# A change to a kernel

A Trainium2 kernel in raw Bass. Each change is traced through the code before it is run; then its result is given, and at the end why.

## The inputs

From the reference program:

~~~python
D_MODEL = 1024
BATCH = 1
SEQ = 1024
DEPTH = 1
HEAD_DIM = 64
N_Q_HEADS = 8
N_KV_HEADS = 2
GQ = N_Q_HEADS // N_KV_HEADS
WINDOW = 128
BLOCK = 128
ROPE_THETA = 10000.0
D_A = N_Q_HEADS * HEAD_DIM
D_KV = N_KV_HEADS * HEAD_DIM
CHUNK = 128
N_GROUPS = 4
D_B = D_MODEL // 2
GROUP_W = D_B // N_GROUPS
EPS = 1e-6
NEG = -1e30
SPLIT_SIZES = [D_A, D_KV, D_KV, D_A,
               D_B, D_B, D_B,
               2 * D_MODEL]
SPLIT_IDX = [int(s) for s in np.cumsum(SPLIT_SIZES)[:-1]]
D_IN = int(sum(SPLIT_SIZES))
DEPTH_2 = 2
PLE_DIM = 256
N_MIXERS = 2
GLA_HEADS = 4
GLA_KEY_DIM = D_MODEL // 2
GLA_VAL_DIM = D_MODEL
GLA_DK = GLA_KEY_DIM // GLA_HEADS
GLA_DV = GLA_VAL_DIM // GLA_HEADS
GLA_GATE_RANK = 16
GLA_GATE_NORMALIZER = 16.0
GLA_CHUNK = 64
GLA_IN = 2 * GLA_KEY_DIM + 2 * GLA_VAL_DIM + GLA_GATE_RANK
FOX_HEADS = 16
FOX_WIDTH = D_MODEL
FOX_HD = FOX_WIDTH // FOX_HEADS
FOX_BLOCK = 128
FOX_IN = 4 * FOX_WIDTH + FOX_HEADS
N_GLA = (DEPTH_2 + 1) // 2
def setup_inputs(seed=0):
    out = dict(first_inputs(seed))
    for name, value in second_inputs(seed + 1).items():
        if name != "x":
            out[name + "_2"] = value
    return out
def setup_inputs(seed=0):
    import zlib
    import numpy as np
    out = dict(_drawn_inputs(seed))
    spreads = {}
    factors = {'g_post': 2.891,
     'sinks': 8.0,
     'ln_v_g': 7.106,
     'ln_v_b': 8.0,
     'norm_mixer_2': 2.978,
     'gla_b_a_2': 2.836,
     'gla_o_norm_2': 6.101,
     'fox_q_norm_2': 8.0,
     'fox_k_norm_2': 8.0,
     'ple_norm_2': 8.0,
     'final_norm_2': 2.728}
    for name, (base, spread) in spreads.items():
        noise = np.random.default_rng([zlib.crc32(name.encode()), seed]).standard_normal(out[name].shape)
        drawn = base * np.exp(spread * noise) if base else spread * noise
        out[name] = __import__('jax').numpy.asarray(drawn.astype(out[name].dtype))
    for name, factor in factors.items():
        out[name] = (out[name] * factor).astype(out[name].dtype)
    return out
~~~

## The kernel

This version passes the check below. Parts that the changes do not touch are left out, as marked.

~~~python
from contextlib import ExitStack
import numpy as np
import concourse.bass as bass
from concourse import mybir
F32 = mybir.dt.float32
F32R = mybir.dt.float32r
I32 = mybir.dt.int32
ALU = mybir.AluOpType
ACT = mybir.ActivationFunctionType
AX = mybir.AxisListType
P = 128
D = 1024
S = 1024
KC = D // P
NB = S // P
HALF = 512
EPS = 1e-6
NEG = -1e30
SWA_HEADS, SWA_KV, HD = 8, 2, 64
GROUPS = 4
GLA_HEADS, GLA_RANK = 4, 16
# ... lines 22 to 42 left out
ROW = {"sinks": (0, 8), "ln_g": (8, 512), "ln_b": (520, 512), "b_s": (1032, 512), "b_a": (1544, 512)}
# ... lines 44 to 47 left out
def build(nc, xT, pT, pos, cols, rows, mats, w_ada, w_tiles, ws_t, w_a2, ple_w, outT):
# ... lines 49 to 51 left out
    def sb(name, shape, at, dt=F32):
# ... lines 53 to 98 left out
    VSH = sb("VSH", [P, 2, 2, P], 184, F32R)
    VSL = sb("VSL", [P, 2, 2, P], 186, F32R)
    PR = sb("PR", [P, 2, 4, 2 * P], 188)
    PTH = sb("PTH", [P, 2, 4 * P], 196, F32R)
    PTL = sb("PTL", [P, 2, 4 * P], 200, F32R)
    SIG = sb("SIG", [P, 2, S], 80)
    NMAX = sb("NMAX", [P, 2, 4], 204)
    NM = sb("NM", [P, 2, 4], 204.0625)
    DEN = sb("DEN", [P, 2, 4], 204.125)
# ... lines 108 to 114 left out
    VNH = sb("VNH", [P, 2, HALF], 164, F32R)
    VNL = sb("VNL", [P, 2, HALF], 168, F32R)
    WSF = sb("WSF", [P, GROUPS, P], 172)
    WSH = sb("WSH", [P, GROUPS, P], 176, F32R)
    WSL = sb("WSL", [P, GROUPS, P], 178, F32R)
# ... lines 120 to 132 left out
    psG = ctx.enter_context(nc.psum_tensor("psG", [P, 4, HALF], F32))
    psA = ctx.enter_context(nc.psum_tensor("psA", [P, 4, HALF], F32))
# ... lines 135 to 138 left out
    def mat(name):
        return MATS[:, MAT[name], :]
    def col(name, j=0):
        return COLS[:, COL[name][0] + j:COL[name][0] + j + 1]
# ... lines 143 to 218 left out
    def sp_inputs(sp):
        sp.dma_start(COLS[:, :], cols).then_inc(consts_loaded, 16)
        sp.dma_start(MATS[:, :, :], mats).then_inc(consts_loaded, 16)
        sp.dma_start(SINK[:, :], rows[:, 0:8].to_broadcast([P, 8])).then_inc(consts_loaded, 16)
        sp.dma_start(POSI[:, :], pos.to_broadcast([P, S])).then_inc(pos_loaded, 16)
# ... lines 224 to 237 left out
    def pool_stream(pool):
        def cut(t, turn, i, first=False):
# ... lines 240 to 243 left out
            nc.gpsimd.tensor_scalar(WH[:, i, :], RAW[:, i % RAW_SLOTS, :], 1.0, 0.0, ALU.mult, ALU.add).then_inc(w_high, 1)
# ... lines 245 to 251 left out
    def three(out, wh, wl, xh, xl, start, stop):
        first = nc.tensor.matmul(out, wh, xh, start=start, stop=False)
        nc.tensor.matmul(out, wh, xl, start=False, stop=False)
        return first, nc.tensor.matmul(out, wl, xh, start=False, stop=stop)
# ... lines 256 to 289 left out
    def gemm_slices(pe, t, u, slot, b, fill=None, begins=0, free=True):
        mark = Begin(1)
        order = [(h, c) for h in range(2) for c in range(KC)] if fill is None else [(h, c) for c in range(KC) for h in range(2)]
        def cut(h, c):
# ... lines 294 to 371 left out
    def pe_swa(pe):
        def body(it, first, last=False):
            for i in range(4):
# ... lines 375 to 405 left out
                for hf in range(2):
                    _, l = three(psA[:, 2, :], VSH[:, i // 2, hf, :], VSL[:, i // 2, hf, :], PTH[:, hf, :], PTL[:, hf, :], hf == 0, hf == 1)
# ... lines 408 to 440 left out
    def pe_spatial(pe, j):
        if j == 0:
            pe.wait_ge(ws_ready, 1)
        for n in (2 * j, 2 * j + 1):
# ... lines 445 to 447 left out
            for g in range(GROUPS):
                gs = slice(g * P, (g + 1) * P)
                _, l = three(psA[:, n % 2, gs], VNH[:, n % 2, gs], VNL[:, n % 2, gs], WSH[:, g, :], WSL[:, g, :], True, True)
# ... lines 451 to 471 left out
    def act_fill(act, f, src, ready, j, shift=None):
# ... lines 473 to 475 left out
        else:
            nc.scalar.activation(AH[:, j, :], src, ACT.Identity, bias=shift).then_inc(a_high, 1)
# ... lines 478 to 489 left out
    def act_root(act, k):
# ... lines 491 to 495 left out
        nc.scalar.activation(RC[:, :], sums, ACT.Sqrt, bias=col("eps"), scale=1.0 / D).then_inc(rms_ready, 1)
# ... lines 497 to 499 left out
    def act_block1_in(act):
        act.wait_ge(consts_loaded, 48)
        nc.scalar.activation(CACT[:, :], COLS[:, COL["c"][0]:COL["c"][0] + KC], ACT.Silu).then_inc(cact_ready, 1)
        nc.scalar.activation(IDR[:, :], mat("ident"), ACT.Copy).then_inc(r_ready, 1)
# ... lines 504 to 510 left out
        nc.scalar.activation(COS[:, :], ABSR[:, :], ACT.Sin, bias=col("half_pi"), scale=-1.0).then_inc(rope_ready, 1)
        nc.scalar.activation(SIN[:, :], RED[:, :], ACT.Sin, scale=col("rope_sign")).then_inc(rope_ready, 1)
# ... lines 513 to 521 left out
    def act_swa(act):
        def cut(n, b):
            for r in range(2):
                hs = slice(64 * r, 64 * r + 64)
                nc.scalar.activation(QX[hs, b, r, :, :], Q[hs, :, bass.ds(n * P, P)], ACT.Copy)
            nc.scalar.activation(VSH[:, b, :, :], V[:, bass.ds(n, 2), :], ACT.Copy)
            for r in range(2):
                hs = slice(64 * r, 64 * r + 64)
# ... lines 530 to 532 left out
        def body(it, first, last=False):
            for i in range(4):
# ... lines 535 to 542 left out
                for j in range(4):
                    nc.scalar.activation(PR[:, i % 2, j, :], psA[:, j // 2, (j % 2) * 256:(j % 2 + 1) * 256], ACT.Exp,
                                         bias=NM[:, i % 2, j:j + 1], accum_out=DEN[:, i % 2, j:j + 1])
# ... lines 546 to 572 left out
    def act_sgu(act):
# ... lines 574 to 576 left out
        for name, dst in (("ln_g", LNG[:, :]), ("ln_b", LNB[:, :]), ("b_s", BSB[:, :, :].rearrange("p g f -> p (g f)"))):
            at, n = ROW[name]
            act.dma_start(dst, rows[:, at:at + n].to_broadcast([P, n])).then_inc(sgu_loaded, 16)
        for v in range(4):
            act.wait_ge(psum_full, U_VB + v + 1)
            nb, cs = slice(4 * (v % 2), 4 * (v % 2) + 4), slice(v // 2 * 2 * P, (v // 2 + 1) * 2 * P)
            nc.scalar.activation(GV[:, nb, cs], unit((U_VB + v) % 2).rearrange("p (n f) -> p n f", n=4), ACT.Gelu).then_inc(psum_free, 1)
        act.wait_ge(ln_stats, 1)
        nc.scalar.activation(RSTD[:, :], MV[:, :, 1], ACT.Sqrt, bias=col("eps")).then_inc(ln_root, 1)
# ... lines 586 to 683 left out
    def dve_rs(dve, k):
# ... lines 685 to 688 left out
        nc.vector.reciprocal(RC[:, :], RC[:, :]).then_inc(rc_ready, 1)
    def dve_norm_fill(dve, k, n_fill, f, gain, shift=None):
# ... lines 691 to 700 left out
        for j in range(KC):
            if j >= 2:
                dve.wait_ge(a_ready, KC * f + j - 1)
            nc.vector.scalar_tensor_tensor(TN[:, j % 2, :], X[:, j, :], gain(j), pair(0), ALU.mult, ALU.mult).then_inc(tn_ready, 1)
# ... lines 705 to 719 left out
    def dve_block1_in(dve):
# ... lines 721 to 728 left out
        nc.vector.scalar_tensor_tensor(GS[:, :], ADA[:, 8:16], 1.0, COLS[:, g0:g0 + KC], ALU.add, ALU.mult).then_inc(ada_ready, 1)
# ... lines 730 to 744 left out
        nc.vector.tensor_tensor(GG[:, :], ADA[:, 16:24], COLS[:, g0:g0 + KC], ALU.mult).then_inc(ada_ready, 1)
    SWA_STEPS = 4
    def dve_swa(dve):
        def cut(n, b):
            dve.wait_ge(qs_high, n + 1)
            for r in range(2):
                hs, to = slice(64 * r, 64 * r + 64), slice(64 * (1 - r), 64 * (1 - r) + 64)
                nc.vector.tensor_tensor(QX[to, b, r, :, :], Q[hs, :, bass.ds(n * P, P)], QX[hs, b, r, :, :].bitcast(F32), ALU.subtract)
            nc.vector.tensor_tensor(VSL[:, b, :, :], V[:, bass.ds(n, 2), :], VSH[:, b, :, :].bitcast(F32), ALU.subtract)
            for r in range(2):
                hs = slice(64 * r, 64 * r + 64)
                l = nc.vector.tensor_tensor(SKB[hs, b, r, :], K[hs, bass.ds(n * P, 2 * P)], SKA[hs, b, r, :].bitcast(F32), ALU.subtract)
            l.then_inc(qs_ready, 1)
        def body(it, last=False):
            for i in range(4):
# ... lines 760 to 765 left out
                if r == 1 and not (last and i == 3):
                    cut(n + 1, (i // 2 + 1) % 2)
                dve.wait_ge(exp_done, u + 1)
                link(nc.vector.tensor_tensor(DENS[:, b, :], DEN[:, b, :], ESUM[:, b, :], ALU.add))
                link(nc.vector.reciprocal(RDEN[:, b, :], DENS[:, b, :]))
                nc.vector.tensor_tensor(PR[:, b, :, :], PR[:, b, :, :], RDEN[:, b, :].unsqueeze(2).to_broadcast([P, 4, 2 * P]),
                                        ALU.mult).then_inc(prob_ready, 1)
# ... lines 773 to 778 left out
        cut(0, 0)
# ... lines 780 to 789 left out
    def dve_gate(dve, g, y, u):
        dve.wait_ge(psum_free, u + 1)
        nc.vector.tensor_tensor(Y[:, y, :], Y[:, y, :], GU[:, g % 2, :], ALU.mult).then_inc(y_gated, 1)
    def dve_sgu(dve):
        dve.wait_ge(sgu_loaded, 64)
        nc.vector.tensor_tensor(WSF[:, :, :], WSF[:, :, :], mat("causal_w").unsqueeze(1).to_broadcast([P, GROUPS, P]),
                                ALU.mult).then_inc(ws_masked, 1)
# ... lines 797 to 807 left out
        link(nc.vector.reciprocal(RSTD[:, :], RSTD[:, :]))
        def normalise(n):
            t = LNT[:, n % 2, :]
            link(nc.vector.tensor_scalar(t, GV[:, n, :], MV[:, n, 0:1], RSTD[:, n:n + 1], ALU.subtract, ALU.mult))
            link(nc.vector.tensor_tensor(t, t, LNG[:, :], ALU.mult))
# ... lines 813 to 839 left out
    def dve_merge(dve):
        dve.wait_ge(y_gated, 12)
        dve_low(1, KC - 1, Y[:, KC - 1, :])
        def merge(it, b, ahead=0):
# ... lines 844 to 846 left out
            nc.vector.tensor_tensor(GA[:, b, :], unit(0), GA[:, b, :], ALU.mult).then_inc(psum_free, 1)
# ... lines 848 to 850 left out
            nc.vector.tensor_tensor(MB[:, b, :], unit(1), GB[:, b, :], ALU.mult).then_inc(psum_free, 1)
            dve.wait_ge(psum_free, j * 2 + (U_PJ + 2))
            nc.vector.tensor_tensor(Y[:, bass.ds(j, 1), :].rearrange("p a f -> p (a f)"), GA[:, b, :], MB[:, b, :],
# ... lines 854 to 861 left out
    def dve_block1_out(dve):
# ... lines 863 to 873 left out
        for j in range(KC):
            if j >= 2:
                dve.wait_ge(x_upd, j - 1)
            link(nc.vector.scalar_tensor_tensor(TN[:, j % 2, :], Y[:, j, :], GG[:, j:j + 1], pair(0), ALU.mult, ALU.mult))
# ... lines 878 to 881 left out
    DK, DV = P, 2 * P
    HALF_BLOCK = P // 2
    N_ST = NB - 1
    GRP = 2 * P
    QIH, QIL = sb("QIH", [P, S], 144, F32R), sb("QIL", [P, S], 148, F32R)
    KIH, KIL = sb("KIH", [P, S], 152, F32R), sb("KIL", [P, S], 156, F32R)
    GVH, GVL = sb("GVH", [P, NB, DV], 160, F32R), sb("GVL", [P, NB, DV], 168, F32R)
# ... lines 889 to 892 left out
    KTH, KTL = sb("KTH", [P, NB, DK], 188, F32R), sb("KTL", [P, NB, DK], 192, F32R)
# ... lines 894 to 898 left out
    STH, STL = sb("STH", [P, 2, DV], 211, F32R), sb("STL", [P, 2, DV], 213, F32R)
# ... lines 900 to 906 left out
    PH, PL = sb("PH", [P, 2, S], 64, F32R), sb("PL", [P, 2, S], 72, F32R)
    PWH, PWL = sb("PWH", [P, 2, S], 80, F32R), sb("PWL", [P, 2, S], 88, F32R)
# ... lines 909 to 977 left out
    def pe_gla_turn(pe, h, g):
        pe.wait_ge(on_ready, h * 4 + (g + 1))
        for d in range(2):
            for b in range(2):
                at = d * GRP + b * P
                l = nc.tensor.transpose(psA[:, 2 + g % 2, at:at + P], OT[:, b, d * P:(d + 1) * P], mat("ident"))
        l.then_inc(ot_full, 1)
    def pe_gla_head(pe, h):
        u, t = gla_units(h), T_GLA + 6 * h
        more = h + 1 < GLA_HEADS
# ... lines 988 to 990 left out
        for n in range(NB):
            l = nc.tensor.matmul(psA[:, n // 4, (n % 4) * P:(n % 4 + 1) * P], LAH[:, n, :], mat("decay_sum"), start=True, stop=True)
# ... lines 993 to 1000 left out
        for n in range(NB):
            l = nc.tensor.transpose(psA[:, 2 + n // 4, (n % 4) * P:(n % 4 + 1) * P], KF[:, n * P:(n + 1) * P], mat("ident"))
# ... lines 1003 to 1005 left out
        for n in range(NB):
            bs = slice(n * P, (n + 1) * P)
            _, l = three(psA[:, n // 4, (n % 4) * P:(n % 4 + 1) * P], KIH[:, bs], KIL[:, bs], QIH[:, bs], QIL[:, bs], True, True)
        l.then_inc(at_full, 1)
        if more:
# ... lines 1011 to 1013 left out
        if more:
# ... lines 1015 to 1019 left out
        def fill(n):
            for _ in range(n):
                if queue:
                    queue.pop(0)()
        if not more:
            fill(GLA_AHEAD_LAST)
        def kv(n):
            if n >= 2:
                pe.wait_ge(st_upd, h * N_ST + (n - 1))
            _, l = three(psA[:, n % 2, 0:DV], KTH[:, n, :], KTL[:, n, :], GVH[:, n, :], GVL[:, n, :], True, True)
# ... lines 1030 to 1038 left out
        fills, turn_fills = (GLA_FILL, GLA_FILL_TURN) if more else (GLA_FILL_LAST, GLA_FILL_TURN_LAST)
        for n in range(NB):
# ... lines 1041 to 1044 left out
            if n % 2 == 0:
                if n >= 4:
                    pe.wait_ge(og_read, h * 4 + (n // 2 - 1))
                for m in (n, n + 1):
                    bs = slice(m * P, (m + 1) * P)
                    three(out(m), ATH[:, bs], ATL[:, bs], GVH[:, m, :], GVL[:, m, :], m == n, False)
# ... lines 1051 to 1054 left out
            if n:
                pe.wait_ge(st_ready, h * N_ST + n)
                bs = slice(n * P, (n + 1) * P)
                _, l = three(out(n), QIH[:, bs], QIL[:, bs], STH[:, (n - 1) % 2, :], STL[:, (n - 1) % 2, :], False, n % 2 == 1)
# ... lines 1059 to 1062 left out
        if not more:
# ... lines 1064 to 1067 left out
    def act_gla_in(act):
# ... lines 1069 to 1073 left out
        at, n = ROW["b_a"]
        act.dma_start(WA2[GLA_RANK:GLA_RANK + 1, :], rows[:, at:at + n]).then_inc(wa_loaded, 16)
# ... lines 1076 to 1082 left out
    def act_gla_logits(act, h):
# ... lines 1084 to 1086 left out
        nc.scalar.activation(EX[:, :], EX[:, :], ACT.Ln, bias=mat("ones")[:, 0:1]).then_inc(la_log, 1)
    def act_gla_head(act, h):
        u = gla_units(h)
        more = h + 1 < GLA_HEADS
# ... lines 1091 to 1105 left out
        if more:
# ... lines 1107 to 1113 left out
        def norm(g):
# ... lines 1115 to 1119 left out
            nc.scalar.activation(RTO[:, 2 * g:2 * g + 2], SSO[:, 2 * g:2 * g + 2], ACT.Sqrt, bias=col("eps"), scale=1.0 / DV).then_inc(os_ready, 1)
# ... lines 1121 to 1123 left out
        for n in range(N_ST):
# ... lines 1125 to 1130 left out
            if n == (3 if more else 2):
                gate(1)
            for j in GLA_CUT.get(n, ()) if not more else ():
                act_fill(act, 4, Y[:, j, :], (og_read, 4 * (j // 2) + 4), j)
        norm(3)
        if not more:
# ... lines 1137 to 1150 left out
    def dve_gla_out(dve, h, g):
# ... lines 1152 to 1154 left out
        for d in range(2):
            y = Y[:, 2 * h + d, g * GRP:(g + 1) * GRP]
            l = nc.vector.scalar_tensor_tensor(y, psA[:, 2 + g % 2, d * GRP:(d + 1) * GRP], col("o_gain", d), y, ALU.mult, ALU.mult)
        l.then_inc(og_read, 1)
    def dve_gla_head(dve, h):
        u = gla_units(h)
        more = h + 1 < GLA_HEADS
# ... lines 1162 to 1165 left out
        link(nc.vector.tensor_scalar(MID[:, :], cum[:, :, HALF_BLOCK - 1], 1.0, None, ALU.mult))
        link(nc.vector.tensor_tensor(FD[:, :], cum[:, 0:N_ST, P - 1], MID[:, 0:N_ST], ALU.subtract))
        nc.vector.tensor_tensor(FD[:, :], FD[:, :], MID[:, 1:NB], ALU.add)
        nc.vector.tensor_tensor(DC[:, :].rearrange("p (n t) -> p n t", t=P), cum, MID[:, :].unsqueeze(2).to_broadcast([P, NB, P]),
# ... lines 1170 to 1173 left out
        nc.vector.scalar_tensor_tensor(QF[:, :], buf("q"), DK ** -0.5, QF[:, :], ALU.mult, ALU.mult).then_inc(psum_free, 1)
# ... lines 1175 to 1177 left out
        nc.vector.tensor_tensor(KF[:, :], buf("k"), KF[:, :], ALU.mult).then_inc(psum_free, 1)
# ... lines 1179 to 1191 left out
        nc.vector.tensor_tensor(ATF[:, :].rearrange("p (n f) -> p n f", f=P), ATF[:, :].rearrange("p (n f) -> p n f", f=P),
                                mat("causal_sum").unsqueeze(1).to_broadcast([P, NB, P]), ALU.mult).then_inc(atf_ready, 1)
        dve.wait_ge(ath_ready, h + 1)
        nc.vector.tensor_tensor(ATL[:, :], ATF[:, :], ATH[:, :].bitcast(F32), ALU.subtract).then_inc(at_ready, 1)
        if more:
            dve_gla_logits(dve, h + 1)
        def update(n):
            dve.wait_ge(kv_full, h * N_ST + (n + 1))
            new = psA[:, n % 2, 0:DV]
            if n == 0:
                nc.vector.tensor_copy(STF[:, 0, :], new).then_inc(st_upd, 1)
                return
            dve.wait_ge(st_upd, h * N_ST + n)
            if n >= 2:
                dve.wait_ge(st_ready, h * N_ST + (n - 1))
            nc.vector.scalar_tensor_tensor(STF[:, n % 2, :], STF[:, (n - 1) % 2, :], FE[:, n - 1:n], new, ALU.mult, ALU.add).then_inc(st_upd, 1)
        def low(n):
            dve.wait_ge(st_high, h * N_ST + (n + 1))
            nc.vector.scalar_tensor_tensor(STL[:, n % 2, :], STF[:, n % 2, :], FE[:, n:n + 1], STH[:, n % 2, :].bitcast(F32),
                                           ALU.mult, ALU.subtract).then_inc(st_ready, 1)
        def normalise(g):
            dve.wait_ge(os_ready, h * 4 + (g + 1))
            gs = slice(2 * g, 2 * g + 2)
            link(nc.vector.reciprocal(RTO[:, gs], RTO[:, gs]))
            if h or g:
                dve.wait_ge(ot_full, h * 4 + g)
            nc.vector.tensor_tensor(OT[:, :, :], psA[:, 2 + g % 2, :].rearrange("p (b f) -> p b f", b=2),
                                    RTO[:, gs].unsqueeze(2).to_broadcast([P, 2, DV]), ALU.mult).then_inc(on_ready, 1)
        update(0)
        for n in range(N_ST):
            if n + 1 < N_ST:
                update(n + 1)
# ... lines 1224 to 1226 left out
            for j in GLA_CUT.get(n, ()) if not more else ():
# ... lines 1228 to 1232 left out
        if not more:
# ... lines 1234 to 1236 left out
    def act_early(act, layer):
        for cs in X_EARLY[layer]:
            act.dma_start(X[:, cs, :], park[:, cs, :]).then_inc(x_early, 16)
# ... lines 1240 to 1268 left out
    def act_scaled(act, layer, f, u0, j):
        act.wait_ge(psum_free, u0 + j + 1)
        act_replace(act, layer + 1, j)
        nc.scalar.activation(AH[:, j, :], X[:, j, :], ACT.Copy, scale=col(f"ple{layer}", j)).then_inc(a_high, 1)
    def dve_scaled(dve, layer, f, j):
        dve.wait_ge(a_high, KC * f + j + 1)
        nc.vector.scalar_tensor_tensor(AL[:, j, :], X[:, j, :], col(f"ple{layer}", j), AH[:, j, :].bitcast(F32),
                                       ALU.mult, ALU.subtract).then_inc(a_ready, 1)
    def dve_mixer_out(dve, layer, f, u0, k, early):
        for j in range(early, KC):
            dve_low(f, j, Y[:, j, :])
        for j in range(KC):
            if j == X_LATE[layer].start:
                dve.wait_ge(x_late, 16 * (layer + 1))
            elif j == 0:
# ... lines 1284 to 1300 left out
    def pe_ple(pe, layer, t0, u0, f, k):
        for j in range(KC):
            if j == 0:
                for n, cut in enumerate(gemm_slices(pe, t0, u0, t0 % 4, u0 % 2, f)):
                    if n == 2 * SCALED_EARLY:
                        pe_sum(pe, k)
                    cut()
# ... lines 1308 to 1314 left out
            for h in range(2):
                hs = slice(h * HALF, (h + 1) * HALF)
                for c in range(2):
                    _, l = three(psG[:, 2 * b + h, :], PWH[:, c, js], PWL[:, c, js], PH[:, c, hs], PL[:, c, hs], c == 0, c == 1)
# ... lines 1319 to 1324 left out
    def dve_ple(dve, layer, u0, k, e):
        dve.wait_ge(rsb_ready, layer + 1)
        for j in range(KC):
# ... lines 1328 to 1330 left out
            nc.vector.tensor_tensor(SG[:, j % 2, :], unit(u0 % 2), RSB[:, :], ALU.mult).then_inc(psum_free, 1)
            dve.wait_ge(sg_ready, KC * layer + j + 1)
            dve.wait_ge(psum_full, u0 + 2 * j + 2)
            nc.vector.tensor_tensor(SG[:, j % 2, :], unit((u0 + 1) % 2), SG[:, j % 2, :], ALU.mult).then_inc(psum_free, 1)
# ... lines 1335 to 1346 left out
    FVH, FVL = sb("FVH", [P, NB, 3 * HD], 176, F32R), sb("FVL", [P, NB, 3 * HD], 182, F32R)
    PF = sb("PF", [P, 2, HALF], 188)
    CF = sb("CF", [P, S], 160)
    FTH, FTL = sb("FTH", [P, 2, HALF], 192, F32R), sb("FTL", [P, 2, HALF], 204, F32R)
# ... lines 1351 to 1353 left out
    FDR = sb("FDR", [P, HALF], 212)
    JUNK = sb("JUNK", [P, 2, S], 216, mybir.dt.bfloat16)
    LF = sb("LF", [P, S], 216)
    FSQ = [sb("FSQ_Q", [P, S], 216), sb("FSQ_K", [P, S], 208)]
    FREX = [sb("FREX_Q", [P, S], 216), sb("FREX_K", [P, S], 188)]
    FN = [Y[:, KC - 1, :], sb("FN_K", [P, S], 196)[:, :]]
    LFT, NCT = sb("LFT", [P, NB, FOX_HEADS], 220), sb("NCT", [P, NB, FOX_HEADS], 220.5)
    FHIDE = sb("FHIDE", [P, P], 221, F32R)
# ... lines 1362 to 1372 stand in the diff
        return int(np.argmax(np.cumsum(FILL_SUM) + sum(FILL_MAX) >= n))
    Q_AT, K_AT = filled(16), filled(32)
    f_min = sem("f_min")
    f_log = sem("f_log")
    f_ready = sem("f_ready")
# ... lines 1378 to 1381 left out
    fsq_ready = sem("fsq_ready")
    fsum_full = sem("fsum_full")
    froot_ready = sem("froot_ready")
    frec_ready = sem("frec_ready")
# ... lines 1386 to 1401 left out
    fm_ready = sem("fm_ready")
    ft_full = sem("ft_full")
    fexp_done = sem("fexp_done")
    ft_high = sem("ft_high")
    ft_ready = sem("ft_ready")
    fpv_done = sem("fpv_done")
    fdr_ready = sem("fdr_ready")
    fo_read = sem("fo_read")
# ... lines 1410 to 1417 left out
    def piece(j):
        r, h, n = PIECES[j]
        lo = max(n * P, h * HALF)
        return r, h, n, lo, (h + 1) * HALF - lo
    FOX_BEGUN = 2
# ... lines 1423 to 1434 stand in the diff
        if x:
            pe.wait_ge(fn_done, p * 2 + 1)
        for n in range(NB):
            l = nc.tensor.transpose(psA[:, n // 4, (n % 4) * P:(n % 4 + 1) * P],
                                    FREX[x][:, n * P:(n + 1) * P], mat("ident"))
        l.then_inc(fspread_full, 1)
    def pe_fox_in(pe):
# ... lines 1442 to 1444 left out
        for n in range(NB):
            l = nc.tensor.transpose(psA[:, 0, n * FOX_HEADS:(n + 1) * FOX_HEADS], LF[0:FOX_HEADS, n * P:(n + 1) * P],
                                    mat("ident")[0:FOX_HEADS, 0:FOX_HEADS])
        l.then_inc(f_turned, 1)
        pe.wait_ge(f_ready, 2)
        for n in range(NB):
            for m in range(n + 1):
                l = nc.tensor.matmul(psA[0:FOX_HEADS, 2 + n // 4, (n % 4) * P:(n % 4 + 1) * P], LFT[:, m, :],
# ... lines 1453 to 1462 stand in the diff
            l = nc.tensor.transpose(psA[:, 2, n * FOX_HEADS:(n + 1) * FOX_HEADS], CF[0:FOX_HEADS, n * P:(n + 1) * P],
                                    mat("ident")[0:FOX_HEADS, 0:FOX_HEADS])
        l.then_inc(f_turned, 1)
        pe_fox_spread(pe, 0, 0)
        for cut in v[6:12]:
            cut()
        pe_fox_spread(pe, 0, 1)
        for cut in v[12:] + gate:
            cut()
        pe.wait_ge(nct_ready, 1)
        pe.wait_ge(fset_ready, 1)
    def pe_fox_pair(pe, p, more):
        nxt = p + 1
        if more:
            queue = [cut for x in range(3) for cut in gemm_slices(pe, *fox_tile(nxt, x))]
            last = list(gemm_slices(pe, *fox_tile(nxt, 3)))
        else:
            one, two = [list(gemm_slices(pe, T_FO + j, U_FO + j, (T_FO + j) % 4, (U_FO + j) % 2, 7, 14 * j)) for j in range(FOX_BEGUN)]
            queue, last = [cut for c in range(0, 2 * KC, 2) for cut in one[c:c + 2] + two[c:c + 2]], []
        fill_max, fill_sum = (FILL_MAX, FILL_SUM) if more else (FILL_MAX_LAST, FILL_SUM_LAST)
        def fill(n, of=queue):
            for _ in range(n):
                if of:
                    of.pop(0)()
        def score(i, r, b):
            n = (i + 1) * P
            for at in range(0, n, HALF):
                ks = slice(at, min(at + HALF, n))
                out = psA[:, 2 * b + at // HALF, 0:ks.stop - at]
# ... lines 1492 to 1496 left out
        def row(r):
            pe.wait_ge(fmax_ready, p * N_S + NB * (r + 1))
            for n in range(NB):
                l = nc.tensor.transpose(psA[:, 2 + n // 4, (n % 4) * P:(n % 4 + 1) * P],
                                        NMX[:, r * NB + n:r * NB + n + 1].to_broadcast([P, P]), mat("ident"))
            l.then_inc(fm_full, 1)
        def turned(j):
# ... lines 1504 to 1513 stand in the diff
            if lo == n * P:
                l = nc.tensor.matmul(psA[:, j % 2, 0:P], FHIDE[:, :], IDR[:, :], start=False, stop=True)
            l.then_inc(ft_full, 1)
        def weigh(j):
            r, h, n, lo, w = piece(j)
# ... lines 1519 to 1528 stand in the diff
            if i == 0:
                pe.wait_ge(fqk_ready, p * 2 + 1)
                pe.wait_ge(fdup_ready, p * 2 + 1)
            elif i == 1:
# ... lines 1533 to 1540 left out
        for n in range(NB):
            l = nc.tensor.transpose(psA[:, n // 4, (n % 4) * P:(n % 4 + 1) * P], VF[:, n * P:(n + 1) * P], mat("ident"))
        l.then_inc(fv_turned, 1)
        for i in range(NB):
            fill(fill_max[NB + 2 + i])
            if i == 0:
                pe.wait_ge(fqk_ready, p * 2 + 2)
                pe.wait_ge(fdup_ready, p * 2 + 2)
                pe.wait_ge(fm_ready, p * 2 + 1)
            elif i == 1:
# ... lines 1551 to 1558 left out
        for j in range(N_P):
            fill(fill_sum[j])
            if more and j == N_P - 1:
                while queue:
                    fill(1)
                fill(2, last)
# ... lines 1565 to 1573 stand in the diff
            fill(4, last)
            pe_fox_spread(pe, nxt, 1)
            fill(2 * KC, last)
            pe.wait_ge(fo_read, p * 4 + 4)
        while queue:
# ... lines 1579 to 1581 left out
        with pe.Fori(0, PAIRS - 1) as p:
            pe_fox_pair(pe, p, True)
        pe_fox_pair(pe, PAIRS - 1, False)
    def act_fox_raw(act, p, x):
        act.wait_ge(psum_full, p * 4 + (U_FOX + x + 1))
# ... lines 1587 to 1594 stand in the diff
            nc.scalar.activation(FX[head_rows(r), r, :], FN[0][head_rows(r), :], ACT.Copy, scale=-1.0).then_inc(fqk_high, 1)
        act.wait_ge(fqk_high, p * 2 + 2)
        for r in range(2):
            act.dma_start(FX2[head_rows(r), r, :].bitcast(F32), FX[head_rows(r), r, :].bitcast(F32)).then_inc(fx2_loaded, 16)
        act.wait_ge(fn_done, p * 2 + 2)
# ... lines 1600 to 1602 left out
    def act_fox_c(act, p, r):
        act.dma_start(CB[:, r, :], fox_c.rearrange("(p r) s -> p (r s)", r=2)[bass.ds(p, 1), r * S:(r + 1) * S].to_broadcast([P, S])).then_inc(cb_loaded[r], 16)
# ... lines 1605 to 1610 left out
    def act_fox_gates(act):
# ... lines 1612 to 1614 left out
        nc.scalar.activation(EXF[fs, :], unit(U_F % 2)[fs, :], ACT.Abs, bias=col("b_f")[fs, :]).then_inc(psum_free, 1)
        act.wait_ge(psum_free, U_F + 1)
        alink(nc.scalar.activation(EXF[fs, :], EXF[fs, :], ACT.Exp, scale=-1.0))
        nc.scalar.activation(EXF[fs, :], EXF[fs, :], ACT.Ln, bias=mat("ones")[fs, 0:1]).then_inc(f_log, 1)
# ... lines 1619 to 1634 left out
    def act_fox_pair(act, p, more):
        u, nxt = p * 4 + U_FOX, p + 1
        def row(r):
            act.wait_ge(fm_full, p * 2 + (r + 1))
            nc.scalar.activation(FX2[max_row(r), r, :], pair(1)[max_row(r), :], ACT.Copy).then_inc(fm_ready, 1)
        def exp(j):
            r, h, n, lo, w = piece(j)
            act.wait_ge(ft_full, p * N_P + (j + 1))
            if j >= 2:
                act.wait_ge(ft_ready, p * N_P + (j - 1))
            nc.scalar.activation(PF[:, j % 2, 0:w], psA[:, j % 2, 0:w], ACT.Exp, bias=PB[:, n, r:r + 1], scale=-1.0).then_inc(fexp_done, 1)
        def high(j):
            r, h, n, lo, w = piece(j)
            act.wait_ge(fexp_done, p * N_P + (j + 1))
            if j >= 2:
                act.wait_ge(fpv_done, p * N_P + (j - 1))
            nc.scalar.activation(FTH[:, j % 2, 0:w], PF[:, j % 2, 0:w], ACT.Copy).then_inc(ft_high, 1)
        if not more:
            act.wait_ge(fqk_ready, 2 * PAIRS)
        act.wait_ge(psum_full, u + 4)
        nc.scalar.activation(Y[:, bass.ds(p, 1), :].rearrange("p a f -> p (a f)"), fox_buf(3), ACT.Silu).then_inc(psum_free, 1)
        nc.scalar.activation(FSPARE[:, :], mat("ones")[:, 0:1], ACT.Exp)
        if not more:
            act_fill(act, 7, Y[:, 0, :], (fo_read, 4), 0)
            act_fill(act, 7, Y[:, 1, :], (fo_read, 8), 1)
        row(0)
        act.wait_ge(fv_turned, p + 1)
        for r in range(2):
            l = nc.scalar.activation(FVH[:, :, 2 * HD * r:2 * HD * r + HD], pair(0).rearrange("p (n f) -> p n f", f=P)[:, :, HD * r:HD * r + HD], ACT.Copy)
        l.then_inc(fv_high, 1)
        if not more:
            for j in range(2, N_FOX_CUT):
                act_fill(act, 7, Y[:, j, :], (fo_read, 4 * (j + 1)), j)
        row(1)
        for j in range(N_P):
            exp(j)
            high(j)
            if more and j == Q_AT:
# ... lines 1673 to 1679 stand in the diff
            act_fox_root(act, nxt)
            act_fox_c(act, nxt, 0)
            act_fox_v(act, nxt)
            act_fox_qk(act, nxt)
            act.wait_ge(fo_read, p * 4 + 4)
            act_fox_c(act, nxt, 1)
    def act_fox(act):
        act_fox_gates(act)
        with act.Fori(0, PAIRS - 1) as p:
            act_fox_pair(act, p, True)
        act_fox_pair(act, PAIRS - 1, False)
    def dve_fox_rec(dve, p):
# ... lines 1692 to 1699 stand in the diff
        nc.vector.scalar_tensor_tensor(FN[x], FN[x], col("k_gain" if x else "q_gain"), pair(0), ALU.mult, ALU.mult).then_inc(fn_done, 1)
    def dve_fox_q(dve, p):
        for r in range(2):
            dve.wait_ge(fqk_high, p * 2 + (r + 1))
            nc.vector.scalar_tensor_tensor(FX[other_rows(r), r, :], FN[0][head_rows(r), :], -1.0, FX[head_rows(r), r, :].bitcast(F32),
                                           ALU.mult, ALU.subtract).then_inc(fqk_ready, 1)
    def dve_fox_k(dve, p):
        for r in range(2):
            dve.wait_ge(fdup_ready, p * 2 + (r + 1))
            nc.vector.scalar_tensor_tensor(FKB[head_rows(r), r, :], FN[1][head_rows(r), :], 8.0, FKA[head_rows(r), r, :].bitcast(F32),
                                           ALU.mult, ALU.subtract).then_inc(fkb_ready, 1)
    def dve_fox_gates(dve):
        fs = slice(0, FOX_HEADS)
        dve.wait_ge(psum_full, U_F + 1)
        nc.vector.tensor_scalar(LF[fs, :], unit(U_F % 2)[fs, :], col("b_f")[fs, :], 0.0, ALU.add, ALU.min).then_inc(f_min, 1)
# ... lines 1715 to 1718 left out
        nc.vector.tensor_copy(LFT[:, :, :].rearrange("p n h -> p (n h)"), psA[:, 0, 0:NB * FOX_HEADS]).then_inc(f_ready, 1)
        for r in range(2):
            nc.vector.memset(FX2[other_rows(r), r, :].bitcast(F32), 0.0)
            link(nc.vector.memset(FKB[other_rows(r), r, :].bitcast(F32), 0.0))
            nc.vector.memset(FKB[max_row(r), r, :].bitcast(F32), -1.0)
# ... lines 1724 to 1735 stand in the diff
            s = r * NB + i
            dve.wait_ge(fs_full, p * N_S + (s + 1))
            if i == 0:
                dve.wait_ge(cb_loaded[r], p * 16 + 16)
# ... lines 1740 to 1743 left out
            nc.vector.tensor_tensor_reduce(out=JUNK[:, s % 2, 0:n], in0=pair((i + 1) % 2)[:, 0:n], in1=CB[:, r, 0:n], scale=1.0, scalar=3e38,
                                           op0=ALU.add, op1=ALU.min, accum_out=NMX[:, s:s + 1]).then_inc(fmax_ready, 1)
        def low(j):
            r, h, n, lo, w = piece(j)
# ... lines 1748 to 1760 stand in the diff
            y = Y[hs, bass.ds(p, 1), h * HALF:(h + 1) * HALF].rearrange("p a f -> p (a f)")
            dve.wait_ge(psum_free, u + 4)
# ... lines 1763 to 1769 stand in the diff
        dve_fox_k(dve, p)
        dve.wait_ge(fv_high, p + 1)
        for r in range(2):
            vs = slice(2 * HD * r, 2 * HD * r + HD)
            l = nc.vector.tensor_tensor(FVL[:, :, vs], pair(0).rearrange("p (n f) -> p n f", f=P)[:, :, HD * r:HD * r + HD],
                                        FVH[:, :, vs].bitcast(F32), ALU.subtract)
        l.then_inc(fv_ready, 1)
        if not more:
# ... lines 1778 to 1781 left out
        for j in range(N_P):
            low(j)
            for step in DIVIDE.get(j, ()):
                divide(*step)
# ... lines 1786 to 1795 stand in the diff
        divide(1, 1, 4)
        if more:
            dve_fox_norm(dve, nxt, 1)
            dve_fox_q(dve, nxt)
    def dve_fox(dve):
# ... lines 1801 to 1806 left out
    def dve_final(dve, k):
        dve_rs(dve, k)
        dve.wait_ge(rs_full, k + 1)
        for j in range(KC):
            nc.vector.scalar_tensor_tensor(X[:, j, :], X[:, j, :], col("final", j), pair(0), ALU.mult, ALU.mult).then_inc(x_final, 1)
# ... lines 1812 to 1819 left out
    def _(sp):
# ... lines 1821 to 1824 left out
    def _(pool):
        pool_stream(pool)
    @block.tensor
    def _(pe):
# ... lines 1829 to 1849 left out
    def _(act):
# ... lines 1851 to 1866 left out
        act_mixer_out(act, 1, 7, U_FO, 5, lambda j: (fo_read, 4 * (j + 1)), N_FOX_CUT)
# ... lines 1868 to 1870 left out
    def _(dve):
# ... lines 1872 to 1878 left out
        dve_norm_fill(dve, 2, 1, 3, lambda j: col("norm0", j))
# ... lines 1880 to 1882 left out
        dve_norm_fill(dve, 4, 2, 6, lambda j: col("norm1", j))
# ... lines 1884 to 1890 left out
def _weight_tiles(x):
    w_in, gla, fox = x["w_in"][0], x["gla_w_in_2"][0], x["fox_w_in_2"][0]
    a = SWA_HEADS * HD
    kv = SWA_KV * HD
    at = np.cumsum([0, a, kv, kv, a, HALF, HALF, HALF, 2 * D])
    half = SWA_HEADS // 2
    def paired(w):
        return w.reshape(-1, SWA_HEADS, HD)[:, [h for j in range(half) for h in (j, j + half)]].reshape(w.shape)
# ... lines 1899 to 1902 left out
    q, k, v, za, u, vb, zb, g = [w_in[:, at[i]:at[i + 1]] for i in range(8)]
# ... lines 1904 to 1922 left out
def _columns(x):
# ... lines 1924 to 1934 left out
    f = np.arange(P) % (HD // 2)
    put("inv_freq", np.float32(10000.0) ** (-(f.astype(np.float32)) / np.float32(HD // 2)))
    put("rope_sign", np.where(np.arange(P) % HD < HD // 2, 1.0, -1.0))
    put("eps", np.full(P, EPS))
    put("eps64", np.full(P, HD * EPS))
    put("half_pi", np.full(P, np.pi / 2))
    return out
def _matrices():
    r, c = np.arange(P)[:, None], np.arange(P)[None, :]
    m = {
        "ident": r == c,
        "ones": np.ones((P, P)),
        "head_ones": r // HD == c // HD,
# ... lines 1948 to 1982 left out
~~~

## The check

Each version is built for the chip and then run in the instruction-level simulator with its race detector on. The run must end, and the outputs must be finite and agree with the reference within bounds. A version can fail by a data race, a semaphore race, a deadlock, NaN or inf, wrong values, a read of memory that it has not written, or a refusal by the build. The simulator fills memory that was never written with NaN and refuses most reads of bytes that still belong to an earlier tile.

## Change 1, to the kernel above

~~~diff
--- before.py
+++ after.py
@@ -1362,11 +1362,12 @@
     FREC = sb("FREC", [P, 2, 2 * NB], 221.5)
     NMX, PB, FSPARE = sb("NMX", [P, 2 * NB], 221.625), sb("PB", [P, NB, 2], 221.6875), sb("FSPARE", [P, 1], 221.75)
     N_S = 2 * NB
-    PIECES = [(r, h, n) for r in range(2) for h in range(2) for n in range(4 * (h + 1))]
+    PIECES = [(r, h, n) for h in range(2) for r in range(2) for n in range(4 * (h + 1))]
     N_P = len(PIECES)
-    ENDS = {3: (0, 0), 11: (0, 1), 15: (1, 0), 23: (1, 1)}
-    FILL_MAX = [0, 0, 0, 0, 1, 1, 1, 1, 2, 0, 0, 2, 1, 1, 1, 1, 1, 1, 2]
-    FILL_SUM = [2, 1, 1, 2, 1, 1, 1, 1, 1, 2, 2, 2, 1, 1, 2, 2, 1, 1, 1, 1, 1, 1, 2, 2]
+    ENDS = [PIECES.index((r, h, 4 * h + 3)) for h in range(2) for r in range(2)]
+    SUMS_AT = HALF - 4 * NB
+    FILL_MAX = [0, 0, 1, 1, 0, 1, 1, 1, 2, 0, 0, 2, 1, 1, 1, 1, 1, 1, 2]
+    FILL_SUM = [3, 2, 1, 2, 1, 1, 1, 2, 1, 1, 1, 1, 1, 1, 1, 1, 1, 1, 1, 1, 1, 1, 2, 2]
     FILL_MAX_LAST = [0, 0, 0, 0, 0, 0, 0, 0, 0, 0, 0, 0, 1, 1, 1, 1, 1, 1, 1]
     FILL_SUM_LAST = [1, 1, 1, 1, 1, 1, 1, 1, 1, 1, 1, 1, 1, 1, 1, 1, 1, 1, 1, 1, 1, 0, 0, 0]
     def filled(n):
@@ -1423,12 +1424,11 @@
     N_FOX_CUT = KC - 1
     def fox_tile(p, x):
         return p * 4 + (T_FOX + x), p * 4 + (U_FOX + x), (T_FOX + x) % 4, (U_FOX + x) % 2
-    def pe_fox_sums(pe, p):
-        pe.wait_ge(fsq_ready, p * 2 + 2)
-        for x in range(2):
-            for n in range(NB):
-                at = x * 2 * NB + 2 * n
-                l = nc.tensor.matmul(psA[:, 0, at:at + 2], FSQ[x][:, n * P:(n + 1) * P], mat("head_ones")[:, 0:P:HD], start=True, stop=True)
+    def pe_fox_sums(pe, p, x):
+        pe.wait_ge(fsq_ready, p * 2 + (x + 1))
+        for n in range(NB):
+            at = SUMS_AT + x * 2 * NB + 2 * n
+            l = nc.tensor.matmul(psA[:, 0, at:at + 2], FSQ[x][:, n * P:(n + 1) * P], mat("head_ones")[:, 0:P:HD], start=True, stop=True)
         l.then_inc(fsum_full, 1)
     def pe_fox_spread(pe, p, x):
         pe.wait_ge(frec_ready, p * 3 + (x + 2))
@@ -1453,10 +1453,11 @@
                                      mat("causal_sum" if m == n else "ones"), start=(m == 0), stop=(m == n))
         l.then_inc(f_turned, 1)
         v, gate = list(gemm_slices(pe, *fox_tile(0, 2))), list(gemm_slices(pe, *fox_tile(0, 3)))
-        for cut in v[:3]:
+        pe_fox_sums(pe, 0, 0)
+        for cut in v[:4]:
             cut()
-        pe_fox_sums(pe, 0)
-        for cut in v[3:6]:
+        pe_fox_sums(pe, 0, 1)
+        for cut in v[4:6]:
             cut()
         pe.wait_ge(f_high, 1)
         for n in range(NB):
@@ -1504,10 +1505,12 @@
             r, h, n, lo, w = piece(j)
             if j >= 2:
                 pe.wait_ge(fexp_done, p * N_P + (j - 1))
-            else:
-                pe.wait_ge(fm_ready, p * 2 + 2)
+            if j == 0:
+                pe.wait_ge(fm_ready, p * 2 + 1)
                 pe.wait_ge(fkb_ready, p * 2 + 2)
                 pe.wait_ge(fx2_loaded, p * 32 + 32)
+            elif PIECES[j] == (1, 0, 0):
+                pe.wait_ge(fm_ready, p * 2 + 2)
             ks, qs, out = slice(n * P, (n + 1) * P), slice(lo, lo + w), psA[:, j % 2, 0:w]
             nc.tensor.matmul(out, FKA[:, r, ks], FX[:, r, qs], start=True, stop=False)
             l = nc.tensor.matmul(out, FKB[:, r, ks], FX2[:, r, qs], start=False, stop=lo > n * P)
@@ -1519,10 +1522,10 @@
             pe.wait_ge(ft_ready, p * N_P + (j + 1))
             if j == 0:
                 pe.wait_ge(fv_ready, p + 1)
-            elif j in (12, 16):
-                pe.wait_ge(fo_read, p * 4 + (1 if j == 12 else 2))
+            elif h and n == 0:
+                pe.wait_ge(fo_read, p * 4 + (r + 1))
             vs = slice(HD * r, HD * r + P)
-            _, l = three(psA[:, 2 + h, HALF - w:HALF], FVH[:, n, vs], FVL[:, n, vs], FTH[:, j % 2, 0:w], FTL[:, j % 2, 0:w],
+            _, l = three(psA[:, 2 + r, HALF - w:HALF], FVH[:, n, vs], FVL[:, n, vs], FTH[:, j % 2, 0:w], FTL[:, j % 2, 0:w],
                          n == 0, j in ENDS)
             l.then_inc(fpv_done, 1)
         for i in range(NB):
@@ -1565,9 +1568,11 @@
             weigh(j)
             if j + 2 < N_P:
                 turned(j + 2)
-            elif more and j == N_P - 2:
+            if more and j == N_P - 2:
                 pe.wait_ge(fexp_done, p * N_P + (N_P - 1))
-                pe_fox_sums(pe, nxt)
+                pe_fox_sums(pe, nxt, 0)
+            if more and j == N_P - 1:
+                pe_fox_sums(pe, nxt, 1)
         if more:
             fill(3, last)
             pe_fox_spread(pe, nxt, 0)
@@ -1587,8 +1592,8 @@
         nc.scalar.activation(FSQ[x][:, :], fox_buf(x), ACT.Square).then_inc(fsq_ready, 1)
         nc.scalar.activation(FN[x], fox_buf(x), ACT.Copy).then_inc(psum_free, 1)
     def act_fox_root(act, p):
-        act.wait_ge(fsum_full, p + 1)
-        nc.scalar.activation(FREC[:, :, :].rearrange("p x n -> p (x n)"), psA[:, 0, 0:4 * NB], ACT.Sqrt, bias=col("eps64")).then_inc(froot_ready, 1)
+        act.wait_ge(fsum_full, p * 2 + 2)
+        nc.scalar.activation(FREC[:, :, :].rearrange("p x n -> p (x n)"), psA[:, 0, SUMS_AT:HALF], ACT.Sqrt, bias=col("eps64")).then_inc(froot_ready, 1)
     def act_fox_qk(act, p):
         act.wait_ge(fn_done, p * 2 + 1)
         for r in range(2):
@@ -1673,7 +1678,7 @@
                 act_fox_raw(act, nxt, 0)
             if more and j == K_AT:
                 act_fox_raw(act, nxt, 1)
-            if not more and j == N_P // 2:
+            if not more and j == ENDS[2] + 1:
                 act_early(act, 1)
         if more:
             nc.scalar.activation(FSPARE[:, :], mat("ones")[:, 0:1], ACT.Sqrt)
@@ -1692,8 +1697,8 @@
         dve.wait_ge(froot_ready, p + 1)
         nc.vector.reciprocal(FREC[:, :, :].rearrange("p x n -> p (x n)"), FREC[:, :, :].rearrange("p x n -> p (x n)")).then_inc(frec_ready, 1)
         dve.wait_ge(frec_ready, p * 3 + 1)
-        for x in range(2):
-            nc.vector.tensor_copy(FREX[x][:, :].rearrange("p (n f) -> p n f", f=HD), FREC[:, x, :].unsqueeze(2).to_broadcast([P, 2 * NB, HD])).then_inc(frec_ready, 1)
+    def dve_fox_rex(dve, x):
+        nc.vector.tensor_copy(FREX[x][:, :].rearrange("p (n f) -> p n f", f=HD), FREC[:, x, :].unsqueeze(2).to_broadcast([P, 2 * NB, HD])).then_inc(frec_ready, 1)
     def dve_fox_norm(dve, p, x):
         dve.wait_ge(fspread_full, p * 2 + (x + 1))
         dve.wait_ge(psum_free, p * 4 + (U_FOX + x + 1))
@@ -1724,12 +1729,14 @@
         nc.vector.memset(FVH[:, :, HD:2 * HD].bitcast(F32), 1.0)
         nc.vector.memset(FVL[:, :, HD:2 * HD].bitcast(F32), 0.0).then_inc(fset_ready, 1)
         dve_fox_rec(dve, 0)
+        dve_fox_rex(dve, 0)
+        dve_fox_rex(dve, 1)
         dve_fox_norm(dve, 0, 0)
         dve_fox_norm(dve, 0, 1)
         dve_fox_q(dve, 0)
-    DIVIDE = {5: [(0, 0, 0)], 6: [(0, 0, 1)], 7: [(0, 0, 2)], 8: [(0, 0, 3)], 9: [(0, 0, 4)],
-              13: [(0, 1, 0), (0, 1, 1)], 14: [(0, 1, 2), (0, 1, 3)], 15: [(0, 1, 4)],
-              17: [(1, 0, 0)], 18: [(1, 0, 1)], 19: [(1, 0, 2)], 20: [(1, 0, 3)], 21: [(1, 0, 4)]}
+    DIVIDE = {5: [(0, 0, 0), (0, 0, 1)], 6: [(0, 0, 2), (0, 0, 3)], 7: [(0, 0, 4)]}
+    DIVIDE.update({9 + step: [(1, 0, step)] for step in range(5)})
+    DIVIDE.update({17 + step: [(0, 1, step)] for step in range(5)})
     def dve_fox_pair(dve, p, more):
         u, nxt = p * 4 + U_FOX, p + 1
         def peak(i, r):
@@ -1748,13 +1755,13 @@
             dve.wait_ge(ft_high, p * N_P + (j + 1))
             nc.vector.tensor_tensor(FTL[:, j % 2, 0:w], PF[:, j % 2, 0:w], FTH[:, j % 2, 0:w].bitcast(F32), ALU.subtract).then_inc(ft_ready, 1)
         def divide(r, h, step):
-            e = 2 * r + h
+            e = 2 * h + r
             hs, ds = head_rows(r), other_rows(r)
             if step == 0:
-                dve.wait_ge(fpv_done, p * N_P + ([j for j in ENDS if ENDS[j] == (r, h)][0] + 1))
+                dve.wait_ge(fpv_done, p * N_P + (ENDS[e] + 1))
             if step < 4:
                 cs = slice(step * P, (step + 1) * P)
-                l = nc.vector.reciprocal(FDR[hs, cs], psA[ds, 2 + h, cs])
+                l = nc.vector.reciprocal(FDR[hs, cs], psA[ds, 2 + r, cs])
                 if step == 3:
                     l.then_inc(fdr_ready, 1)
                 return
@@ -1763,7 +1770,7 @@
             dve.wait_ge(fdr_ready, p * 8 + (2 * e + 1))
             nc.vector.tensor_tensor(FDR[hs, :], FDR[hs, :], y, ALU.mult).then_inc(fdr_ready, 1)
             dve.wait_ge(fdr_ready, p * 8 + (2 * e + 2))
-            nc.vector.tensor_tensor(y, psA[hs, 2 + h, :], FDR[hs, :], ALU.mult).then_inc(fo_read, 1)
+            nc.vector.tensor_tensor(y, psA[hs, 2 + r, :], FDR[hs, :], ALU.mult).then_inc(fo_read, 1)
         nc.vector.tensor_copy(PB[:, :, :], NCT[:, :, bass.ds(p * 2, 2)])
         for i in range(NB):
             peak(i, 0)
@@ -1786,10 +1793,13 @@
             if not more and 2 + j < N_FOX_CUT:
                 dve_low(7, 2 + j, Y[:, 2 + j, :])
         divide(1, 1, 0)
-        divide(1, 1, 1)
         if more:
             dve_fox_rec(dve, nxt)
+            dve_fox_rex(dve, 0)
+        divide(1, 1, 1)
         divide(1, 1, 2)
+        if more:
+            dve_fox_rex(dve, 1)
         divide(1, 1, 3)
         if more:
             dve_fox_norm(dve, nxt, 0)
~~~

### Trace

**Step 1. The hunks in order.**
- `PIECES` becomes h-major. `ENDS` becomes a list. `SUMS_AT` is new, and `FILL_MAX` and `FILL_SUM` change.
- `pe_fox_sums` handles one x per call, in columns from `SUMS_AT` of psA bank 0, with `fsum_full` +1 per call.
- `pe_fox_in`: sums 0 comes before `v[:4]`, sums 1 after it.
- `turned`: the `fm_ready` wait splits into +1 at j=0 and +2 at (1,0,0).
- `weigh`: bank `2 + r`; the `fo_read` wait is at `h and n == 0`.
- PE piece loop: sums 0 at j=22, sums 1 at j=23.
- `act_fox_root`: waits for `p * 2 + 2` and reads `SUMS_AT:HALF`.
- `act_early` moves to `ENDS[2] + 1`.
- `dve_fox_rex` splits out of `dve_fox_rec`; prologue calls are added.
- `DIVIDE` is rewritten, and `divide` gets e=2h+r and bank 2+r.
- The tail of `dve_fox_pair` interleaves rec and rex with the divides.

**Step 2. Piece table.** Pieces are j 0-3 = (0,0), 4-7 = (1,0), 8-15 = (0,1), 16-23 = (1,1), written (r,h). `ENDS` = [3,7,15,23], N_P = 24. `j in ENDS` is legal on a list and marks the last n of each group. The first n has lo=h*512 and w=512, so `start` covers the full bank width.

**Step 3. Fill counts.** `FILL_MAX` has 19 entries summing to 17, one at a time 2 (index 3), 5 (index 7), 7, 9, 15, 17. `FILL_SUM` has 24 entries summing to 31, for 48 cuts = 3 tiles of 16. `filled(16)`: 17+3=20, so Q_AT=0. `filled(32)`: cumulative 3,5,6,8,9,10,11,13,14,15 reaches 32 at index 9, so K_AT=9. At ACT j=9 K needs PE's fill at j=9, which follows weigh(8) and turned(10). weigh(8) needs `fo_read` 4p+1, given at DVE j=7. No cycle. K's first cut falls in `fill_max[18]` and can need the gate unit freed; ACT's Silu frees it ahead of `row(0)`, so it does not depend on that point of PE.

**Step 4. Can raw(nxt,·) overwrite live bytes earlier than before?** FSQ_Q is 216-220 over JUNK. ACT j=0 comes after ACT's `row(1)`, which follows `fm_full`, which follows `fmax_ready` 16; JUNK is finished. FN_K at 196-200 was last read by `dve_fox_k`, before the DVE piece loop. FSQ_K at 208-212 starts two pieces earlier; what else sits at 208 is in left-out lines. FTL ends at 208 and FDR starts at 212.

**Step 5. `fm_ready` weakened: is bank 0 or FX2 touched too early?** turned(0) writes bank 0, last read by peak i=7 of r=1. `row(1)` on PE waits for `fmax_ready` 16p+16. The old turned(0) waited for the result of `row(1)`, so `row(1)` must precede it on PE or the passing code would hang. Bank 0 is free. turned(0..3) read only FX2 r=0, covered by +1. j=4 is (1,0,0) and waits for +2; later r=1 pieces follow on PE.

**Step 6. Does weigh(0) overwrite bank 2 while ACT's `row(1)` still reads `pair(1)`?** weigh(0) precedes turned(4), so the +2 wait has not happened. weigh(0) waits for `ft_ready` 24p+1, from low(0), which waits for `ft_high`, from high(0), which waits for `fexp_done`, from exp(0). ACT issues `row(1)` before exp(0). The Trainium skill's PSUM page calls the ScalarE queue strict FIFO, and increments fire on an engine instruction's completion. The kernel relies on the same property where only the second FVH copy carries `fv_high`. The chain closes it, unless the race detector treats completions within ACT as unordered.

**Step 7. weigh against divide.** e0 (bank 2) waits for `fpv_done` 4 at DVE j=5 and gives `fo_read` 1 at j=7; weigh(8) waits for 1. e1 (bank 3) waits for 8 at j=9 and gives 2 at j=13; weigh(16) waits for 2. e2 (bank 2) waits for 16 at j=17 and finishes at 21, while weigh(16..23) write bank 3. e3 waits for 24 after the loop. PE waits for `fo_read` 4p+4 before the next pair. No bank is read and written together. For deadlock: weigh(3), (7) and (15) need only low() calls already issued before those divides.

**Step 8. `fdr_ready`.** The execution order e0,e1,e2,e3 matches 2e+1 and 2e+2 for base 8p. FDR row halves alternate, and each step-4 product waits for its counts. Y's halves are finished in another order, but consumers wait for multiples of 4.

**Step 9. Sums in the loop.** At j=22 PE waits for `fexp_done` 24p+23, so exp(22) has read bank 0. Sums 0 writes columns 480-495. turned(23) is in bank 1. Sums 1 writes 496-511 after weigh(23). No piece writes bank 0 between them. A `start=True` clears bits, not data, so x=0's results survive x=1's clears. Each call raises `fsum_full`: pair p ends at 2p+2, matching the root wait. The root reads 32 columns into 32 of FREC.

**Step 10. Prologue.** PE has waited for `f_ready` 2, and the LFT copy that reads bank 0 increments that semaphore; the other increment is left out. The decay matmuls use banks 2 and 3. Sums 0 waits for `fsq_ready` 1, whose raw call waits only for `psum_full` U_FOX+1. Where ACT places the raw calls is left out; the old sums also came before `f_high`. A dependency on `v[:3]` is not visible.

**Step 11. FREC and FREX.** rec adds 1, rex(0) 2, rex(1) 3; PE spreads wait for 3p+2 and 3p+3. rec's `frec_ready` 3p+1 wait still precedes both rex calls. FREX_Q covers FSQ_Q only after both sums calls, through `fsum_full` and `froot_ready`. FREX_K at 188-192 covers PF; high(23) is finished because low(23) waited for `ft_high`. The spread writes banks 0 and 1 only after frec, hence after ACT's root and exp(23). The DVE tail needs weigh(23), both sums, ACT's root and, for `dve_fox_norm(dve, nxt, 0)` ahead of `divide(1, 1, 4)`, PE's spread 0, none of which waits for e3, so no loop forms.

**Step 12. `act_early` at j=16.** exp(16) waited for `ft_full` 17, so every r=0 score piece (up to 15) is finished. The old j=12 had the same relation to the old r=0 end at 11. The exact bytes of X it overwrites are left out.

**Step 13. Weighing.** No certain fault appears. All operands keep their shape and engine. The riskiest new access is weigh(0) writing bank 2 after ACT's `row(1)` read; the `ft_ready` wait closes it through ACT's order. Next are the unseen contents at 208 and the unseen ACT prologue. A pass is forecast; a data race would be the likeliest failure.

Verdict before the run: it passes the check (chance of passing: 85 in 100).

### Result

The version passed the check.

## Why change 1 passed

A near version failed with a data race:

~~~text
PsumBankConflict: PSUM bank conflict (core 0): Activation READ(psA) and the earlier PE WRITE(psA) both use PSUM bank 4, partitions 0-31, and nothing orders them: the earlier instruction is PE instruction #7057 and engine Activation is only synchronized with PE instructions through #7049.
Prior Instruction I-7671 :  PE Matmult out=[dt.float32@psA_set+494:[[2048, 128], [1, 2]]] in=[dt.float32@MATS_55_set+256:[[1280, 128], [64, 2]], dt.float32@FSQ_Q_174_set+896:[[1024, 128], [1, 128]]] start_tensor_calc=True stop_tensor_calc=True tile_size=(128, 128) tile_position=(0, 0)  update:S[fsum_full]++1
[cut]
~~~

From that version to this one:

~~~diff
--- before.py
+++ after.py
@@ -1569,6 +1569,9 @@
             if j + 2 < N_P:
                 turned(j + 2)
-            if more and j in (N_P - 4, N_P - 2):
-                pe_fox_sums(pe, nxt, (j - (N_P - 4)) // 2)
+            if more and j == N_P - 2:
+                pe.wait_ge(fexp_done, p * N_P + (N_P - 1))
+                pe_fox_sums(pe, nxt, 0)
+            if more and j == N_P - 1:
+                pe_fox_sums(pe, nxt, 1)
         if more:
             fill(3, last)
@@ -1676,5 +1679,5 @@
             if more and j == K_AT:
                 act_fox_raw(act, nxt, 1)
-            if not more and j == N_P // 2:
+            if not more and j == ENDS[2] + 1:
                 act_early(act, 1)
         if more:
~~~

The easiest place to break is the tail of the piece loop. There `pe_fox_sums` writes psA bank 0 while ACT may still be reading score pieces from the same bank.

`turned(22)` writes `psA[:, 0, 0:256]` and exp(22) reads it. Now `if more and j == N_P - 2:` places sums 0 at j=22, behind `pe.wait_ge(fexp_done, p * N_P + (N_P - 1))`. That is 24p+23, the increment of exp(22). Sums 1 follows at j=23. Piece 23 uses bank 1, so no later score enters bank 0. The root waits for both calls at `p * 2 + 2`.

The near version issued sums 0 at j=20, just after `turned(22)`, with no `fexp_done` wait. Its message names psA column 494 = 480 + 2·7, the last x=0 matmul. PE #7057 is eight past #7049, matching the eight sums matmuls, and #7049 is then likely the last matmul of `turned(22)`. The ACT read is likely exp(22); the message does not name it.

Columns 480-495 and 0-255 are disjoint. The deciding rule is therefore per bank: the PSUM page says two engines collide on one bank × quadrant even at different addresses, and the message reports bank 4, partitions 0-31. The `act_early` move is not tested by that message.

On a chip. No chip run of this version is shown, and a pass in the simulator leaves that open.

The trace in hindsight. The forecast was right. Step 9 decided it: it tied 24p+23 to exp(22), kept piece 23 in bank 1 and matched `fsum_full` 2p+2. Recounted: the fills give 17 + 31 = 48, K_AT is 9 against 11 before, and `SUMS_AT` is 480. The pass settles, for the checker, step 6's doubt about order within ACT, step 4's unseen contents at 208, step 10's unseen raw calls and step 12's unseen X bytes. Those of steps 4, 10 and 12 rested on left-out lines, and step 5 partly inferred the place of PE's `row(1)` from the passing code.

To carry over. When small PE results are moved into spare columns of a PSUM bank that a pipelined loop still uses, check that PE waits for the last other-engine read of that whole bank, counting pieces already issued ahead; disjoint columns do not help.
